# A change to a kernel

A Trainium2 kernel in raw Bass. Each change is traced through the code before it is run; then its result is given, and at the end why.

## The inputs

From the reference program:

~~~python
D_MODEL = 1024
BATCH = 1
SEQ = 256
DEPTH = 2
EPS = 1e-6
D_FF = -(-8 * D_MODEL // (3 * 256)) * 256
POOL_WINDOWS = (2, 4, 8, 16)
POOL_WIDTH = D_MODEL // 2
POOL_GROUP = POOL_WIDTH // len(POOL_WINDOWS)
HGRN_HEADS = 4
HGRN_DK = 128
HGRN_DV = (D_MODEL // 2) // HGRN_HEADS
HGRN_CHUNK = 64
HGRN_KW = HGRN_HEADS * HGRN_DK
HGRN_VW = HGRN_HEADS * HGRN_DV
HYB_IN = POOL_WIDTH + 2 * HGRN_KW + 2 * HGRN_VW
HYB_OUT = POOL_WIDTH + HGRN_VW
DIL_GROUPS = ((128, 1), (512, 4), (2048, 16))
ATT_HEADS_PER_GROUP = 8
ATT_HEAD_DIM = 64
ATT_GROUP_WIDTH = ATT_HEADS_PER_GROUP * ATT_HEAD_DIM
N_ATT_HEADS = len(DIL_GROUPS) * ATT_HEADS_PER_GROUP
ATT_QKV = 3 * len(DIL_GROUPS) * ATT_GROUP_WIDTH
ATT_OUT = ATT_GROUP_WIDTH
REL_BUCKETS = 32
REL_MAX_DIST = 2048
N_HYB = (DEPTH + 1) // 2
N_ATT = DEPTH // 2
HEAD_DIM = 128
BLOCK = 128
GRID_W = 64
NEG_INF = -1e30
RET_HEADS = D_MODEL // 256
RET_DK = 128
RET_DV = 256
RET_CHUNK = 128
RET_THETA = 10000.0
SWA_KV_HEADS = 2
def setup_inputs(seed=0):
    out = dict(first_inputs(seed))
    for name, value in second_inputs(seed + 1).items():
        if name != "x":
            out[name + "_2"] = value
    return out
def setup_inputs(seed=0):
    import zlib
    import numpy as np
    out = dict(_drawn_inputs(seed))
    spreads = {}
    factors = {'ret_norm_2': 4.264,
     'swa_q_norm_2': 8.0,
     'swa_k_norm_2': 8.0,
     'swa_sink_2': 8.0,
     'ax_q_norm_2': 8.0,
     'ax_k_norm_2': 8.0}
    for name, (base, spread) in spreads.items():
        noise = np.random.default_rng([zlib.crc32(name.encode()), seed]).standard_normal(out[name].shape)
        drawn = base * np.exp(spread * noise) if base else spread * noise
        out[name] = __import__('jax').numpy.asarray(drawn.astype(out[name].dtype))
    for name, factor in factors.items():
        out[name] = (out[name] * factor).astype(out[name].dtype)
    return out
~~~

## The kernel

This version passes the check below. Parts that the changes do not touch are left out, as marked.

~~~python
from contextlib import ExitStack
import concourse.bass as bass
from concourse import mybir
F32 = mybir.dt.float32
F32R = mybir.dt.float32r
ALU = mybir.AluOpType
ACT = mybir.ActivationFunctionType
AX = mybir.AxisListType.X
P = 128
S = 256
D = 1024
KD = D // P
# ... lines 13 to 27 left out
PHASES = [("hyb_in", 10), ("hyb_out", 4), ("ffn0", 3 * NG1), ("qkv", 18), ("att_out", 2), ("ffn1", 3 * NG1),
          ("even_in", 18), ("even_out", 8), ("mlp0", 2 * NG2), ("odd_in", 6), ("odd_out", 4), ("mlp1", 2 * NG2)]
# ... lines 30 to 37 left out
BLOCK0 = {"hyb_in": 0, "qkv": 5, "even_in": 14, "odd_in": 23}
Y_DONE = [2 * FIRST[_name] for _name in ("ffn0", "qkv", "ffn1", "even_in", "mlp0", "odd_in", "mlp1")] + [HALVES]
COLS, _n = {}, 0
for _name, _k in [("c", 8), ("g_pre", 32), ("b_shift", 32), ("b_scale", 32), ("g_two", 32), ("pool_scale", 4),
                  ("lb", 4), ("hgrn_norm", 1), ("ret_norm", 8), ("swa_q", 1), ("swa_k", 1), ("ax_q", 1), ("ax_k", 1)]:
    COLS[_name] = _n
    _n += _k
NCOLS = _n
# ... lines 46 to 49 left out
proj_free
gate_ready hid_ready hhid_hi hhid_lo
mrelu mhid mhid_hi mhid_lo
band_in lb_step lb_act pool_d pool_dc pool_y pool_yc
# ... lines 54 to 63 stand in the diff
    with ExitStack() as ctx:
        s = {name: ctx.enter_context(nc.semaphore(name)) for name in SEMS}
        raw_in = [s[f"raw_in{i}"] for i in range(RAW)]
        ada_in = [s["ada_in0"], s["ada_in1"]]
        bias_in = [s["bias_in0"], s["bias_in1"], s["bias_in2"]]
        def sb(stack, name, shape, dt=F32):
            return stack.enter_context(nc.sbuf_tensor(name, shape, dt))
        ps = ctx.enter_context(nc.psum_tensor("ps", [P, 8, 512], F32))
# ... lines 72 to 79 left out
        cols = sb(ctx, "cols", [P, NCOLS])
# ... lines 81 to 87 left out
        with ExitStack() as first:
# ... lines 89 to 92 left out
            with ExitStack() as r:
                xn1 = sb(r, "xn1", [P, 2, D])
                h321 = sb(r, "h321", [P, 2, 512])
                vtab = sb(r, "vtab", [33, 24 + 8])
# ... lines 97 to 136 left out
        with ExitStack() as r:
            f3 = sb(r, "f3", [P, 26, S])
            tok3 = sb(r, "tok3", [P, 2, 1280])
            sq3 = sb(r, "sq3", [P, 2, 512])
            rs3 = sb(r, "rs3", [P, 2, 512])
# ... lines 142 to 148 stand in the diff
            prob3 = sb(r, "prob3", [P, 3, 512])
            pt3 = sb(r, "pt3", [P, 2, 512])
            yhi3 = sb(r, "yhi3", [P, 8, S], F32R)
# ... lines 152 to 156 left out
        def col(name, i=0, n=1):
            return cols[:, COLS[name] + i:COLS[name] + i + n]
# ... lines 159 to 164 left out
        def bcast(ap, n):
            return ap.unsqueeze(1).to_broadcast([ap.shape[0], n, ap.shape[1]])
        def row_of(ap, n):
# ... lines 168 to 174 stand in the diff
            if b < 14:
                return 2 * (b % 3)
            return 4 + 2 * ((b - (14 if b < 23 else 23)) % 2)
# ... lines 178 to 196 left out
        def splits_after(j, k):
            if j == 0:
                return [(k + 1) // 2] if k in (1, 3, 5) else []
            at = (3, 7) if j % 2 == 0 else (7, 7)
            return [next_halves(j)[i] for i in range(2) if at[i] == k]
# ... lines 202 to 259 left out
        def _(sp):
# ... lines 261 to 312 left out
            proj(FIRST["even_in"], t["w_in_even_2"][0], EVEN)
# ... lines 314 to 316 left out
            load(FIRST["odd_in"], 0, src_up(t["w_in_odd_2"][0], ODD_K))
            proj(FIRST["odd_in"] + 1, t["w_in_odd_2"][0], ODD_Q)
            load(FIRST["odd_in"] + 5, 0, src_up(t["w_in_odd_2"][0], ODD_V))
# ... lines 320 to 322 left out
            for i in range(4):
                tt, c = i // 2, slice((i % 2) * 512, (i % 2 + 1) * 512)
# ... lines 325 to 328 left out
        def _(pool):
# ... lines 330 to 369 left out
                              [[1, P], [DH * VLEN_DIL, DG], [1, S]])
                pool.dma_start(dbias[:, h % 2, :, :], src).then_inc(DL_BIAS[h % 2], 16)
# ... lines 372 to 378 stand in the diff
                if h >= 3:
                    pool.wait_ge(s["sw_z"], 2 * (h - 2))
                src = bass.AP(t["vec_swa"].tensor, t["vec_swa"].offset + h * VLEN_SWA, [[1, P], [1, 3 * P]])
# ... lines 382 to 388 stand in the diff
            def split(H, it=0):
                if isinstance(it, int) and H >= HALVES:
# ... lines 391 to 397 left out
            def evac(b, done, kind, dst, f, tok, it=0, per=0):
                act.wait_ge(s["pe_used"], done + 12 * it)
                pair = pair_of(b)
                if kind == "B":
                    out = f[:, bass.ds(dst + per * it, 4), :].rearrange("p a (i t) -> p a i t", i=2)
                    A.copy(out, unpaired(flat(pair), 4)).then_inc(s["proj_free"], 1)
                elif kind == "A":
                    A.copy(tok[:, :, dst:dst + 512].rearrange("p a (i t) -> p a i t", i=2),
                           unpaired(flat(pair), 2)).then_inc(s["proj_free"], 1)
                else:
                    A.copy(f[:, dst[0]:dst[0] + 2, :].rearrange("p a (i t) -> p a i t", i=2),
                           unpaired(ps[:, pair, :], 2))
                    A.copy(tok[:, :, dst[1]:dst[1] + 256].rearrange("p a (i t) -> p a i t", i=2),
                           unpaired(ps[:, pair + 1, :], 2)) \
                        .then_inc(s["proj_free"], 1)
            def proj(name, blocks, f, tok, at=0, it=0, per=0, last=None):
                for b, (kind, _, dst) in enumerate(blocks):
                    for q in range(4):
                        if b == last and q == 3:
                            evac(BLOCK0[name] + at + b, 2 * FIRST[name] + 4 * (at + b + 1), kind, dst, f, tok, it, per)
                        split(2 * (FIRST[name] + 2 * (at + b)) + 4 + q, it)
                    if b != last:
                        evac(BLOCK0[name] + at + b, 2 * FIRST[name] + 4 * (at + b + 1), kind, dst, f, tok, it, per)
# ... lines 421 to 432 left out
            def square_y(p, i):
                c = slice((i % 2) * 512, (i % 2 + 1) * 512)
# ... lines 435 to 437 left out
            def square_x(j, i):
                c = slice((i % 2) * 512, (i % 2 + 1) * 512)
# ... lines 440 to 442 left out
            def root(dst, half, total, sem_mean, n, sem_root):
                act.wait_ge(s[sem_mean], n)
                small_n[0] += 1
                A.activation(dst, half, ACT.Ln, bias=total, scale=1.0 / D).then_inc(s["act_step"], 1)
# ... lines 447 to 542 left out
            act.dma_start(cols[:, :], t["cols"]).then_inc(s["cols_in"], 16)
            act.dma_start(ident[:, :], t["ident"]).then_inc(s["const_in"], 16)
            act.dma_start(vtab[:, :], t["vtab"]).then_inc(s["const_in"], 16)
# ... lines 546 to 575 left out
            for b in range(3):
                proj("hyb_in", HYB[b:b + 1], f1, tok1, b)
                if b == 1:
                    act.wait_ge(s["proj_free"], 2)
# ... lines 580 to 595 left out
            act.wait_ge(s["proj_free"], 3)
# ... lines 597 to 635 left out
            act.wait_ge(s["proj_free"], 5)
# ... lines 637 to 705 left out
            f3l = f3[:, :, :].rearrange("p a b -> p (a b)")
# ... lines 707 to 711 left out
            def sw_square(i):
                act.wait_ge(s["proj_free"], 15 + (i + 1) // 2)
                if i >= 2:
                    act.wait_ge(s["nr_ssq"], i - 1)
                A.activation(sq3[:, i % 2, :], f3l[:, SWA_CHUNKS[i]:SWA_CHUNKS[i] + 512], ACT.Square) \
                    .then_inc(s["nr_sq"], 1)
            def sw_root(i):
                act.wait_ge(s["nr_ssq"], i + 1)
                if i >= 2:
                    act.wait_ge(s["nr_done"], i - 1)
                rsqrt(rs3[:, i % 2, :], ps[:, SWA_SSQ_BANK[i], :], 1.0 / P, s["nr_ln"], i + 1, s["nr_r"])
            def sw_khi(i):
                act.wait_ge(s["nr_done"], i + 1)
                A.copy(qkhi[:, i, :], f3l[:, SWA_CHUNKS[i]:SWA_CHUNKS[i] + 512]).then_inc(s["qkv_hi"], 1)
            def sw_exp(h):
                act.wait_ge(s["sw_z"], 2 * h + 2)
                for u in range(2):
                    p = prob3[:, h % 3, u * S:(u + 1) * S]
                    A.activation(p, p, ACT.Exp, scale=-1.0, bias=small[:, 0, 2 * h + u:2 * h + u + 1],
                                 accum_out=small[:, 1, 2 * h + u:2 * h + u + 1]).then_inc(s["sw_e"], 1)
                A.activation(small[:, 3, 2 * h:2 * h + 2], small[:, 0, 2 * h:2 * h + 2], ACT.Exp,
                             bias=sinkt[:, h:h + 1]).then_inc(s["sw_sink"], 1)
            def sw_copy(h):
                act.wait_ge(s["sw_t"], h + 1)
                if h >= 2:
                    act.wait_ge(s["sw_o"], h - 1)
                A.copy(pt3[:, h % 2, :], ps[:, 2, :]).then_inc(s["sw_tc"], 1)
            def sw_yhi(i):
                act.wait_ge(s["sw_o"], 2 * i + 2)
# ... lines 741 to 754 left out
            def ret_hi(h):
                act.wait_ge(s["rt_g"], h + 1)
                A.copy(hhi[:, 2 * h:2 * h + 2, :].rearrange("p a b -> p (a b)"),
                       f3l[:, 2048 + 512 * h:2560 + 512 * h]).then_inc(s["rt_hi"], 1)
# ... lines 759 to 860 left out
            act.wait_ge(s["proj_free"], 23)
# ... lines 862 to 881 left out
            def ax_square(i):
                act.wait_ge(s["proj_free"], 24 + (i + 1) // 2)
                if i >= 2:
                    act.wait_ge(s["ax_ssq"], i - 1)
                A.activation(sq3[:, i % 2, :], f3l[:, AX_CHUNKS[i]:AX_CHUNKS[i] + 512], ACT.Square) \
                    .then_inc(s["ax_sq"], 1)
            def ax_root(i):
                act.wait_ge(s["ax_ssq"], i + 1)
                if i >= 2:
                    act.wait_ge(s["ax_done"], i - 1)
                rsqrt(rs3[:, i % 2, :], ps[:, AX_SSQ_BANK[i], :], 1.0 / P, s["ax_ln"], i + 1, s["ax_r"])
            def ax_hi(i):
                act.wait_ge(s["ax_roped"], i + 1)
                A.copy(qkhi[:, i, :], f3l[:, AX_CHUNKS[i]:AX_CHUNKS[i] + 512]).then_inc(s["ax_khi"], 1)
            def ax_exp(h):
                act.wait_ge(s["ax_z"], h + 1)
                if h >= 3:
                    act.wait_ge(s["ax_t"], h - 2)
                for u in range(2):
                    A.activation(prob3[:, h % 3, u * S:(u + 1) * S], ps[:, h % 2, u * S:(u + 1) * S], ACT.Exp,
                                 bias=small[:, 0, 2 * h + u:2 * h + u + 1],
                                 accum_out=small[:, 1, 2 * h + u:2 * h + u + 1]).then_inc(s["ax_e"], 1)
            def ax_copy(h):
                act.wait_ge(s["ax_t"], h + 1)
                if h >= 2:
                    act.wait_ge(s["ax_o"], h - 1)
                A.copy(pt4[:, h % 2, :], ps[:, 2, :]).then_inc(s["ax_tc"], 1)
            def ax_yhi(i):
                act.wait_ge(s["ax_o"], 2 * i + 2)
                A.copy(y3[i], ps[:, 3, :]).then_inc(s["ax_hi"], 1)
# ... lines 912 to 914 left out
            A.copy(f3[:, 8:10, :].rearrange("p a (i t) -> p a i t", i=2), unpaired(ps[:, 4, :], 2)) \
                .then_inc(s["proj_free"], 1)
# ... lines 917 to 944 left out
            A.copy(tok3[:, :, 0:256].rearrange("p a (i t) -> p a i t", i=2), unpaired(ps[:, 7, :], 2)) \
                .then_inc(s["proj_free"], 1)
            act.wait_ge(s["ax_ssq"], 5)
            act.wait_ge(s["ax_done"], 3)
            A.activation(rs3[:, 0, :], ps[:, AX_SSQ_BANK[4], :], ACT.Ln, bias=eps[:, 0:1], scale=1.0 / P) \
                .then_inc(s["ax_ln"], 1)
# ... lines 951 to 953 left out
            act.wait_ge(s["ax_ln"], 5)
            A.activation(rs3[:, 0, :], rs3[:, 0, :], ACT.Exp, scale=-0.5).then_inc(s["ax_r"], 1)
# ... lines 956 to 981 left out
        def _(dve):
            V = nc.vector
            steps = [0]
            def link(ins):
                steps[0] += 1
                ins.then_inc(s["dve_step"], 1)
                dve.wait_ge(s["dve_step"], steps[0])
# ... lines 989 to 995 left out
            def ada_item(acc, b, n, k, it=0):
# ... lines 997 to 1002 left out
                else:
                    dve.wait_ge(s["ada_step"], 8 * b + k + 16 * it)
                    ins = V.scalar_tensor_tensor(out=out, in0=ada_ring[:, kh, kk, :], scalar=sc[:, k:k + 1],
# ... lines 1006 to 1010 left out
            def ada_first(a):
                dve.wait_ge(raw_in[a % RAW], 16 * (a // RAW + 1))
                mine = [kk for kk in range(4) if kk not in ada_direct(a)]
                for kk in mine:
# ... lines 1015 to 1018 left out
                    else:
                        ins = V.scalar_tensor_tensor(out=out, in0=w, scalar=sc[:, k:k + 1], in1=out, op0=ALU.mult,
# ... lines 1021 to 1036 left out
            def gate_add(j, bank):
                dve.wait_ge(s["gates_sum"], j + 1)
                dve.wait_ge(s[f"wrow_in{j % 2}"], 16 * (j // 2 + 1))
                V.tensor_tensor(gg[:, j % 2, :], flat(bank), gg[:, j % 2, :], ALU.add).then_inc(s["gate_added"], 1)
            def gate_gain(j):
                dve.wait_ge(s["gate_added"], j + 1)
                dve.wait_ge(s["grow_in"], 16 * (j + 1))
                V.tensor_tensor(gg[:, j % 2, :], gg[:, j % 2, :], grow[:, :], ALU.mult).then_inc(s["gates_ready"], 1)
# ... lines 1045 to 1050 left out
            def mean_y(p, tt):
                dve.wait_ge(s["ssq_y"], 4 * p + 2 * tt + 1)
                V.tensor_scalar(small[:, 5, 5 + tt:6 + tt], stat[:, 2 * tt:2 * tt + 1], 1.0 / D, EPS, ALU.mult,
                                ALU.add).then_inc(s["mean_y"], 1)
            def mean_x(j, tt):
                dve.wait_ge(s["ssq_x"], 4 * j + 2 * tt + 1)
                V.tensor_scalar(small[:, 5, 7 + tt:8 + tt], stat[:, 4 + 2 * tt:5 + 2 * tt], 1.0 / D, EPS, ALU.mult,
                                ALU.add).then_inc(s["mean_x"], 1)
# ... lines 1059 to 1065 left out
            def update_x(p, tt):
                dve.wait_ge(s["root_y"], 2 * p + tt + 1)
                dve.wait_ge(s["y_gated"], 4 * p + 2 * tt + 2)
                for i in (2 * tt, 2 * tt + 1):
                    V.scalar_tensor_tensor(out=x[:, tt, cols_of(i)], in0=xn_of(p)[1][:, i % 2, :],
                                           scalar=r_y[:, tt:tt + 1], in1=x[:, tt, cols_of(i)], op0=ALU.mult,
                                           op1=ALU.add).then_inc(s["x_ready"], 1)
# ... lines 1073 to 1106 left out
            def pre(j):
                def shifted(k):
# ... lines 1109 to 1111 left out
                    V.tensor_scalar(h32_slot(j, k), turned_ps(j, k), scol[:, j, k:k + 1], shcol[:, j, k:k + 1],
                                    ALU.mult, ALU.add).then_inc(s["h32_ready"], 1)
                if j < 4:
                    shifted(1)
                for k in range(KD):
# ... lines 1117 to 1123 left out
                    else:
                        dve.wait_ge(s["hhi_ready"], 8 * j + bank_last(j, k) + 1)
                        V.scalar_tensor_tensor(out=lo, in0=turned_ps(j, k), scalar=scol[:, j, k:k + 1], in1=hi,
                                               op0=ALU.mult, op1=ALU.subtract).then_inc(s["hlo_ready"], 1)
# ... lines 1128 to 1192 left out
            link(V.tensor_scalar(col("ax_q"), col("ax_q"), HEAD_SCALE, None, ALU.mult))
# ... lines 1194 to 1211 left out
            V.tensor_scalar(lbt[:, 4:8], lbt[:, 0:4], -1.0, 1.0, ALU.mult, ALU.add).then_inc(s["lb_done"], 1)
# ... lines 1213 to 1224 left out
            V.tensor_tensor(QG, fl[:, 0:1024], fl[:, 1024:2048], ALU.mult).then_inc(s["hg_prep"], 1)
# ... lines 1226 to 1235 left out
            def level(lv):
# ... lines 1237 to 1248 left out
                V.tensor_tensor(tot[1][:, 0:nb], t3[:, :, 0], t3[:, :, 1], ALU.mult).then_inc(s["hg_step"], 1)
# ... lines 1250 to 1269 left out
            for c in range(2):
# ... lines 1271 to 1275 left out
                V.tensor_tensor(yv, yv, fl[:, 2048 + 512 * c:2560 + 512 * c], ALU.mult).then_inc(s["hg_fin"], 1)
# ... lines 1277 to 1321 left out
            def dl_norm(p):
                dve.wait_ge(s["dl_o"], p + 1)
                V.tensor_tensor(yd, ps[:, 2, 0:S], pt2[:, 18 * P:20 * P], ALU.mult).then_inc(s["dl_y"], 1)
# ... lines 1325 to 1356 left out
            f3l = f3[:, :, :].rearrange("p a b -> p (a b)")
            f3rl = f3r[:, :, :].rearrange("p a b -> p (a b)")
            HE, HX = 2 * FIRST["even_in"], 2 * FIRST["even_out"]
            def next_split(b, q):
                split(HE + 4 * b + 4 + q)
            def sw_norm(i):
                dve.wait_ge(s["nr_r"], i + 1)
                f = f3l[:, SWA_CHUNKS[i]:SWA_CHUNKS[i] + 512]
                V.scalar_tensor_tensor(out=f, in0=f, scalar=col("swa_q" if i else "swa_k"), in1=rs3[:, i % 2, :],
                                       op0=ALU.mult, op1=ALU.mult).then_inc(s["nr_done"], 1)
            def sw_klo(i):
                dve.wait_ge(s["qkv_hi"], i + 1)
                c = slice(SWA_CHUNKS[i], SWA_CHUNKS[i] + 512)
                V.tensor_tensor(f3rl[:, c], f3l[:, c], qkhi[:, i, :].bitcast(F32), ALU.subtract) \
                    .then_inc(s["qkv_lo"], 1)
            def sw_scores(h):
# ... lines 1373 to 1377 left out
                for u in range(2):
                    win = bass.AP(full.tensor, full.offset + 3 * P - 1 - u * P, [list(full.ap[0]), [-1, S]])
                    V.tensor_tensor_reduce(out=prob3[:, h % 3, u * S:(u + 1) * S], in0=ps[:, h % 2, u * S:(u + 1) * S],
                                           in1=win, scale=-1.0, scalar=nsink[:, h:h + 1], op0=ALU.add, op1=ALU.min,
                                           accum_out=small[:, 0, 2 * h + u:2 * h + u + 1]).then_inc(s["sw_z"], 1)
            def sw_divide(h):
                l = small[:, 1, 2 * h:2 * h + 2]
                dve.wait_ge(s["sw_e"], 2 * h + 2)
                dve.wait_ge(s["sw_sink"], h + 1)
                link(V.tensor_tensor(l, l, small[:, 3, 2 * h:2 * h + 2], ALU.add))
                link(V.reciprocal(small[:, 4, 2 * h:2 * h + 2], l))
                for u in range(2):
                    p = prob3[:, h % 3, u * S:(u + 1) * S]
                    ins = V.tensor_scalar(p, p, small[:, 4, 2 * h + u:2 * h + u + 1], None, ALU.mult)
                ins.then_inc(s["sw_pn"], 1)
            def sw_ylo(i):
                dve.wait_ge(s["sw_hi"], i + 1)
                V.tensor_tensor(ylo3[:, 2 * i:2 * i + 2, :].rearrange("p a b -> p (a b)"), ps[:, 3, :],
                                yhi3[:, 2 * i:2 * i + 2, :].rearrange("p a b -> p (a b)").bitcast(F32),
                                ALU.subtract).then_inc(s["sw_lo"], 1)
            def decay_of(h):
                dve.wait_ge(s["dec_step"], 3)
                V.tensor_scalar(decay[:, h, :], dist[:, 0, :], lgam[:, 0, h:h + 1], None, ALU.mult) \
                    .then_inc(s["dec_step"], 1)
                dve.wait_ge(s["dec_step"], 4 + 2 * h)
# ... lines 1403 to 1417 stand in the diff
                dve.wait_ge(s["sw_t"], 8)
                if h >= 2:
                    dve.wait_ge(s["rt_o"], h - 1)
                V.scalar_tensor_tensor(out=prob3[:, h % 2, :], in0=ps[:, h % 2, :], scalar=HEAD_SCALE,
                                       in1=decay[:, h, :], op0=ALU.mult, op1=ALU.mult).then_inc(s["rt_p"], 1)
            def ret_norm(h):
                dve.wait_ge(s["rt_r"], h + 1)
                for c in range(2):
                    V.scalar_tensor_tensor(out=f3l[:, 4096 + 512 * h + c * S:4096 + 512 * h + (c + 1) * S],
                                           in0=ps[:, 2, c * S:(c + 1) * S],
                                           scalar=col("ret_norm", 2 * h + c),
                                           in1=rs3[:, h % 2, 0:S], op0=ALU.mult, op1=ALU.mult).then_inc(s["rt_y"], 1)
            def ret_gate(h):
                dve.wait_ge(s["rt_sig"], h + 1)
                dve.wait_ge(s["rt_y"], 2 * h + 2)
                g = f3l[:, 2048 + 512 * h:2560 + 512 * h]
                V.tensor_tensor(g, g, f3l[:, 4096 + 512 * h:4608 + 512 * h], ALU.mult).then_inc(s["rt_g"], 1)
            def ret_lo(h):
                dve.wait_ge(s["rt_hi"], h + 1)
                V.tensor_tensor(hlo[:, 2 * h:2 * h + 2, :].rearrange("p a b -> p (a b)"),
                                f3l[:, 2048 + 512 * h:2560 + 512 * h],
                                hhi[:, 2 * h:2 * h + 2, :].rearrange("p a b -> p (a b)").bitcast(F32),
# ... lines 1440 to 1446 stand in the diff
            next_split(0, 2)
            next_split(0, 3)
# ... lines 1449 to 1553 left out
            def ax_norm(i):
                dve.wait_ge(s["ax_r"], i + 1)
                f = f3l[:, AX_CHUNKS[i]:AX_CHUNKS[i] + 512]
                V.scalar_tensor_tensor(out=f, in0=f, scalar=col("ax_q" if i else "ax_k"), in1=rs3[:, i % 2, :],
# ... lines 1558 to 1569 stand in the diff
                V.tensor_tensor(f3rl[:, c], f3l[:, c], qkhi[:, i, :].bitcast(F32), ALU.subtract) \
                    .then_inc(s["ax_klo"], 1)
            def ax_max(h):
                dve.wait_ge(s["ax_s"], h + 1)
                V.tensor_reduce(small[:, 0, 2 * h:2 * h + 2], ps[:, h % 2, :].rearrange("p (u s) -> p u s", u=2), AX,
                                ALU.max, negate=True).then_inc(s["ax_z"], 1)
            def ax_divide(h):
                dve.wait_ge(s["ax_e"], 2 * h + 2)
                link(V.reciprocal(small[:, 4, 2 * h:2 * h + 2], small[:, 1, 2 * h:2 * h + 2]))
                for u in range(2):
                    p = prob3[:, h % 3, u * S:(u + 1) * S]
                    ins = V.tensor_scalar(p, p, small[:, 4, 2 * h + u:2 * h + u + 1], None, ALU.mult)
                ins.then_inc(s["ax_pn"], 1)
            def ax_ylo(i):
                dve.wait_ge(s["ax_hi"], i + 1)
                V.tensor_tensor(hlo[:, 2 * i:2 * i + 2, :].rearrange("p a b -> p (a b)"), ps[:, 3, :],
                                hhi[:, 2 * i:2 * i + 2, :].rearrange("p a b -> p (a b)").bitcast(F32),
                                ALU.subtract).then_inc(s["ax_lo"], 1)
# ... lines 1588 to 1594 stand in the diff
            split(H0 + 8)
            ax_klo(0)
            split(H0 + 9)
# ... lines 1598 to 1602 left out
            ax_klo(1)
            ax_rope(2)
            ax_max(0)
            ax_klo(2)
# ... lines 1607 to 1618 left out
            ax_klo(3)
# ... lines 1620 to 1627 left out
            ax_klo(4)
# ... lines 1629 to 1647 left out
        def _(pe):
            def mm(out, lhsT, rhs, first=True, last=True):
                return pe.matmul(out, lhsT, rhs, start=first, stop=last, skip_group_check=True)
            def three(out, stat_hi, stat_lo, mov_hi, mov_lo, first, last):
                mm(out, stat_hi, mov_hi, first, False)
                mm(out, stat_hi, mov_lo, False, False)
# ... lines 1654 to 1659 left out
            def half(H, it, k):
# ... lines 1661 to 1664 left out
            def proj(name, blocks, at=0, it=0, j=None):
                for i, (kind, _, _) in enumerate(blocks):
# ... lines 1667 to 1669 left out
                    if b >= 3:
                        pe.wait_ge(s["proj_free"], free_for(b) + 3 * it)
# ... lines 1672 to 1830 left out
            mm(ps[0:8, 7, :], vtab[:, 24:32], voh[:, 3 * VLEN_DIL:]).then_inc(s["vec_dil"], 1)
# ... lines 1832 to 1846 left out
            pe.wait_ge(s["proj_free"], 1)
# ... lines 1848 to 1855 left out
            def level_scores(lv):
# ... lines 1857 to 1864 left out
                if lv == NM - 1:
                    pe.wait_ge(s["proj_free"], 4)
# ... lines 1867 to 1875 left out
            for i in range(8):
                b = 3 + i // 4
                if i % 4 == 0:
                    pe.wait_ge(s["proj_free"], b - 2)
# ... lines 1880 to 1887 left out
            pe.wait_ge(s["proj_free"], 5)
# ... lines 1889 to 1932 left out
            pe.wait_ge(s["proj_free"], 12)
# ... lines 1934 to 1950 left out
            def dl_turn(p, i):
                n = 5 * p + i
                pe.wait_ge(s["dl_e"], 4 * p + (2 if i < 2 else 4))
                if n < 2:
                    pe.wait_ge(s["proj_free"], 14 if n else 10)
# ... lines 1956 to 1992 left out
            pe.wait_ge(s["proj_free"], 11)
            for q in range(4):
                proj_half("A", pair_of(13), HV + q, q)
                if q == 1:
                    pe.wait_ge(s["proj_free"], 13)
# ... lines 1998 to 2024 left out
            f3l = f3[:, :, :].rearrange("p a b -> p (a b)")
            HE, HX = 2 * FIRST["even_in"], 2 * FIRST["even_out"]
            def even_half(b, q):
                if q == 0:
                    pe.wait_ge(s["proj_free"], free_for(14 + b))
                proj_half(EVEN[b][0], pair_of(14 + b), HE + 4 * b + q, q)
            def sw_sums(i):
                pe.wait_ge(s["nr_sq"], i + 1)
                if i >= 3:
                    pe.wait_ge(s["sw_tc"], i - 2)
                if i == 4:
                    pe.wait_ge(s["nr_r"], 4)
                mm(ps[:, SWA_SSQ_BANK[i], :], ones[:, :], sq3[:, i % 2, :]).then_inc(s["nr_ssq"], 1)
            def sw_scores(h):
# ... lines 2039 to 2041 left out
                else:
                    pe.wait_ge(s["nr_r"], 2 + h)
                kh = qkhi[:, 0, (h // 4) * S:(h // 4 + 1) * S]
                qh = qkhi[:, 1 + h // 2, (h % 2) * S:(h % 2 + 1) * S]
                for u in range(2):
                    q = slice((1 - u) * P, (2 - u) * P)
# ... lines 2048 to 2050 left out
            def sw_turn(h):
                pe.wait_ge(s["sw_pn"], h + 1)
                if h:
                    pe.wait_ge(s["sw_tc"], h)
                    pe.wait_ge(s["nr_r"], min(h, 2) + 3)
# ... lines 2056 to 2060 left out
            def sw_values(h):
                pe.wait_ge(s["sw_tc"], h + 1)
                if h and h % 2 == 0:
                    pe.wait_ge(s["sw_lo"], h // 2)
                a = 1024 + (h // 4) * P
                for st in range(2):
# ... lines 2067 to 2081 stand in the diff
                    pe.wait_ge(s["rt_p"], h - 1)
                for i in range(2):
                    m = mm(ps[:, h % 2, i * S:(i + 1) * S], f3[:, 4 + h, i * P:(i + 1) * P], f3[:, h, :])
                m.then_inc(s["rt_s"], 1)
            def ret_out(h):
# ... lines 2087 to 2089 left out
                for c in range(2):
                    for i in range(2):
                        m = mm(ps[:, 2, c * S:(c + 1) * S], tok3[:, i, h * S + c * P:h * S + (c + 1) * P],
                               prob3[:, h % 2, i * S:(i + 1) * S], i == 0, i == 1)
                m.then_inc(s["rt_o"], 1)
            def ret_sums(h):
# ... lines 2096 to 2098 left out
                for c in range(2):
                    m = mm(ps[:, 3, 0:S], ones[:, :], sq3[:, h % 2, c * S:(c + 1) * S], c == 0, c == 1)
                m.then_inc(s["rt_ssq"], 1)
            def even_out(e):
                hi, lo = (yhi3, ylo3) if e < 8 else (hhi, hlo)
                c = e % 8 // 2
                pe.wait_ge(s["sw_lo" if e < 8 else "rt_lo"], c + 1)
                if e == 0:
                    pe.wait_ge(s["proj_free"], 23)
                down_half(HX + e, 0, hi[:, 2 * c:2 * c + 2, :], lo[:, 2 * c:2 * c + 2, :], e % 2, e == 0)
            proj("even_in", EVEN[0:1], 0, j=4)
# ... lines 2110 to 2156 left out
            even_half(6, 1)
            sw_values(6)
            even_half(6, 2)
# ... lines 2160 to 2170 stand in the diff
            ret_scores(0)
            even_half(8, 0)
            ret_scores(1)
# ... lines 2174 to 2196 left out
            mlp(FIRST["mlp0"], 0, 5, 4)
            turn(6, 6)
            HI, HO = 2 * FIRST["odd_in"], 2 * FIRST["odd_out"]
# ... lines 2200 to 2217 stand in the diff
                    q = slice((1 - u) * P, (2 - u) * P)
                    m = three(ps[:, h % 2, u * S:(u + 1) * S], qh[:, q], f3r[:, h, q],
                              kh, f3r[:, 8 + h // 4, :], u == 0, u == 1)
                m.then_inc(s["ax_s"], 1)
            def ax_turn(h):
# ... lines 2223 to 2230 stand in the diff
                                         prob3[:, h % 3, u * S + st * P:u * S + (st + 1) * P], ident[:, :])
# ... lines 2232 to 2240 stand in the diff
                    m = mm(ps[:, 3, (h % 2) * S:(h % 2 + 1) * S], tok3[:, st, a:a + P],
                           pt4[:, h % 2, st * S:(st + 1) * S], st == 0, st == 1)
                m.then_inc(s["ax_o"], 1)
            def ax_out(i, tokens=(0, 1), last=True):
                pe.wait_ge(s["ax_lo"], i // 2 + 1)
# ... lines 2246 to 2248 left out
            def value_part(h, parts):
                wh, wl = half(HI + 10 + h, 0, 4)
                for kk in parts:
                    k = 4 * h + kk
                    for tt in range(2):
                        ts = slice(tt * P, (tt + 1) * P)
# ... lines 2255 to 2258 left out
            up(HI, 0, 4, 6)
            pe.wait_ge(s["proj_free"], free_for(24))
            proj_half("B", 6, HI + 2, 0)
# ... lines 2262 to 2280 stand in the diff
            ax_scores(1)
            proj_half("B", 4, HI + 9, 3, parts=(1,))
            pe.wait_ge(s["proj_free"], 25)
# ... lines 2284 to 2290 left out
            value_part(1, (2, 3))
            ax_sums(4)
            ax_turn(2)
# ... lines 2294 to 2306 stand in the diff
            ax_turn(4)
            ax_out(2)
# ... lines 2309 to 2321 left out
            pe.wait_ge(s["ax_lo"], 4)
# ... lines 2323 to 2325 left out
def constants():
    import numpy as np
    f = np.float32
    s_, t_ = np.arange(S)[:, None], np.arange(S)[None, :]
    out = {"ident": np.eye(P, dtype=f)}
    band = np.zeros((P, 2, 4, S), f)
    for g, win in enumerate((2, 4, 8, 16)):
        m = ((s_ <= t_) & (s_ > t_ - win)) / np.minimum(t_ + 1, win) - (s_ == t_)
        band[:, :, g, :] = m.astype(f).reshape(2, P, S).transpose(1, 0, 2)
    out["band"] = band.reshape(P, 2048)
    a, b = np.arange(P)[:, None], np.arange(P)[None, :]
    masks = [a == b] + [(a // (2 * m) == b // (2 * m)) & (a // m % 2 == 0) & (b // m % 2 == 1)
                        for m in (1, 2, 4, 8, 16, 32, 64)]
    out["masks"] = np.stack(masks, 1).astype(f)
    voh = np.zeros((33, 3 * VLEN_DIL + VLEN_SWA), f)
    voh[32] = NEG
    rel = 127 - np.arange(VLEN_DIL)
    dist = -rel
    df = np.maximum(dist, 1).astype(f)
    large = 16 + (np.log(df / f(16)) / f(np.log(2048 / 16)) * f(16)).astype(np.int32)
    bucket = np.where(dist < 16, dist, np.minimum(large, 31))
    for g, (win, dil) in enumerate(((128, 1), (512, 4), (2048, 16))):
        ok = (dist >= 0) & (dist % dil == 0) & (dist // dil <= win // dil) & (dist < S)
        i = np.nonzero(ok)[0]
        voh[bucket[i], g * VLEN_DIL + i] = 1
        voh[32, g * VLEN_DIL + i] = 0
    rel = 255 - np.arange(VLEN_SWA)
    n = np.abs(rel)
    nf = np.maximum(n, 1).astype(f)
    large = 8 + (np.log(nf / f(8)) / f(np.log(128 / 8)) * f(8)).astype(np.int32)
    bucket = np.where(rel > 0, 16, 0) + np.where(n < 8, n, np.minimum(large, 15))
    i = np.nonzero(n <= 128)[0]
# ... lines 2358 to 2360 left out
    d = (t_ - s_).astype(f).reshape(2, P, S).transpose(1, 0, 2)
    out["dist"] = np.stack([np.maximum(d, 0), np.maximum(-d, 0)], 1).reshape(P, 2, 512)
# ... lines 2363 to 2384 stand in the diff
    b = np.asarray(v["ada_b"]).reshape(4, 3, D)
    parts = {
        "c": c(v["c"]), "g_pre": c(v["norm_pre"]), "b_shift": c(b[:, 0]), "b_scale": c(b[:, 1]),
# ... lines 2388 to 2399 stand in the diff
def kernel(**inputs):
    import numpy as np
# ... lines 2402 to 2404 left out
    arrays = {name: np.ascontiguousarray(inputs[name]) for name in DIRECT}
# ... lines 2406 to 2408 left out
    for name, a in arrays.items():
        t[name] = nc.dram_tensor(f"in_{name}", a.shape, mybir.dt.from_np(a.dtype), kind="ExternalInput").ap()
# ... lines 2411 to 2416 left out
~~~

## The check

Each version is built for the chip and then run in the instruction-level simulator with its race detector on. The run must end, and the outputs must be finite and agree with the reference within bounds. A version can fail by a data race, a semaphore race, a deadlock, NaN or inf, wrong values, a read of memory that it has not written, or a refusal by the build. The simulator fills memory that was never written with NaN and refuses most reads of bytes that still belong to an earlier tile.

## Change 1, to the kernel above

~~~diff
--- before.py
+++ after.py
@@ -54,10 +54,10 @@
 sig_ready hg_prep hg_scores hg_masked hg_merged hg_step hg_copied hg_o hg_sq hg_ssq hg_r hg_ln hg_fin hyb_hi hyb_lo
 vec_dil vec_dil_c vec_out vec_swa
 bias_in0 bias_in1 bias_in2 dl_bias0 dl_bias1 dl_s0 dl_s dl_z dl_e dl_t dl_tc dl_td dl_o dl_r dl_y dl_yhi dl_ylo gate_added
-even_in nr_sq nr_ssq nr_ln nr_r nr_done rp_rot rp_done
+even_in nr_sq nr_ssq nr_ln nr_r nr_done rp_done
 dec_step dec_ready rt_sig rt_g rt_s rt_p rt_o rt_sq rt_ssq rt_ln rt_r rt_y rt_hi rt_lo
 sw_s sw_z sw_e sw_pn sw_t sw_tc sw_tl sw_o qkv_hi qkv_lo sw_sink sw_hi sw_lo
-ax_sq ax_ssq ax_ln ax_r ax_done ax_rot ax_roped ax_khi ax_klo ax_s ax_z ax_e ax_pn ax_t ax_tc ax_o ax_hi ax_lo
+ax_sq ax_ssq ax_ln ax_r ax_done ax_roped ax_khi ax_klo ax_s ax_z ax_e ax_pn ax_t ax_tc ax_o ax_hi ax_lo
 out_done dve_step act_step one_ready
 """.split()
 def program(nc, t):
@@ -142,7 +142,6 @@
             dist = sb(r, "dist", [P, 2, 512])
             decay = sb(r, "decay", [P, HL, 512])
             rope = sb(r, "rope", [P, 2, S])
-            rotm = sb(r, "rotm", [P, P])
             lgam = sb(r, "lgam", [P, 4, 8])
             sinkt = sb(r, "sinkt", [P, 8])
             sbias = sb(r, "sbias", [P, 3, 3 * P])
@@ -168,7 +167,7 @@
             return bass.AP(ap.tensor, ap.offset, [[0, P], [1, n]])
         SWA_CHUNKS = [24 * S] + [16 * S + 512 * i for i in range(4)]
         AX_CHUNKS = [8 * S] + [512 * i for i in range(4)]
-        AX_SSQ_BANK, AX_ROT_BANK = (0, 0, 1, 6, 4), (1, 2, 3, 0, 1)
+        AX_SSQ_BANK = (0, 0, 1, 6, 4)
         def pair_of(b):
             if b in (12, 13):
                 return (6, 1)[b - 12]
@@ -372,7 +371,6 @@
             pool.wait_ge(s["hlo_ready"], 8 * 5)
             pool.dma_start(dist[:, :, :], t["dist"]).then_inc(s["even_in"], 16)
             pool.dma_start(rope[:, :, :], t["rope_ret"]).then_inc(s["even_in"], 16)
-            pool.dma_start(rotm[:, :], t["rot_ret"]).then_inc(s["even_in"], 16)
             pool.dma_start(lgam[:, 0, :], row_of(t["ret_decay_logit_2"], 8)).then_inc(s["even_in"], 16)
             pool.dma_start(sinkt[:, :], row_of(t["swa_sink_2"], 8)).then_inc(s["even_in"], 16)
             for h in range(8):
@@ -382,7 +380,6 @@
                 pool.dma_start(sbias[:, h % 3, :], src).then_inc(bias_in[h % 3], 16)
             pool.wait_ge(s["hlo_ready"], 8 * 7)
             pool.dma_start(rope[:, :, :], t["rope_ax"]).then_inc(s["even_in"], 16)
-            pool.dma_start(rotm[:, :], t["rot_ax"]).then_inc(s["even_in"], 16)
         @block.scalar
         def _(act):
             A = nc.scalar
@@ -1403,15 +1400,20 @@
                 V.scalar_tensor_tensor(out=decay[:, h, :], in0=dist[:, 1, :], scalar=lgam[:, 0, 4 + h:5 + h],
                                        in1=decay[:, h, :], op0=ALU.mult, op1=ALU.add) \
                     .then_inc(s["dec_step"], 1)
+            def rotate(f):
+                r, c = [pt3[:, i, :].rearrange("p (a b) -> p a b", a=2) for i in range(2)]
+                for to, at in ((slice(0, 64), slice(64, P)), (slice(64, P), slice(0, 64))):
+                    V.tensor_tensor(r[to], f[at], bcast(rope[at, 1, :], 2), ALU.mult)
+                link(V.tensor_tensor(c, f, bcast(rope[:, 0, :], 2), ALU.mult))
+                return V.tensor_tensor(f, c, r, ALU.add)
             def ret_rope(i):
                 f = f3l[:, 512 * i:512 * i + 512].rearrange("p (a b) -> p a b", a=2)
-                r = pt3[:, i % 2, :].rearrange("p (a b) -> p a b", a=2)
-                dve.wait_ge(s["rp_rot"], i + 1)
-                dve.wait_ge(s["sw_o"], 8)
-                V.tensor_tensor(f, f, bcast(rope[:, 0, :], 2), ALU.mult)
-                link(V.tensor_tensor(r, ps[:, i, :].rearrange("p (a b) -> p a b", a=2), bcast(rope[:, 1, :], 2),
-                                     ALU.mult))
-                V.tensor_tensor(f, f, r, ALU.add).then_inc(s["rp_done"], 1)
+                dve.wait_ge(s["proj_free"], 20 + i // 2)
+                if i:
+                    dve.wait_ge(s["rp_done"], i)
+                else:
+                    dve.wait_ge(s["sw_o"], 8)
+                rotate(f).then_inc(s["rp_done"], 1)
             def ret_scores(h):
                 dve.wait_ge(s["rt_s"], h + 1)
                 dve.wait_ge(s["dec_ready"], 2 + h)
@@ -1440,7 +1442,7 @@
                                 ALU.subtract).then_inc(s["rt_lo"], 1)
             next_split(0, 0)
             next_split(0, 1)
-            dve.wait_ge(s["even_in"], 16 * 5)
+            dve.wait_ge(s["even_in"], 16 * 4)
             V.tensor_scalar(nsink[:, :], sinkt[:, :], -1.0, None, ALU.mult)
             link(V.tensor_scalar(lgam[:, 2, :], lgam[:, 0, :], -1.0, None, ALU.mult))
             V.tensor_tensor(lgam[:, 1, :], lgam[:, 0, :], lgam[:, 2, :], ALU.min).then_inc(s["dec_step"], 1)
@@ -1558,12 +1560,10 @@
                                        op0=ALU.mult, op1=ALU.mult).then_inc(s["ax_done"], 1)
             def ax_rope(i):
                 f = f3l[:, AX_CHUNKS[i]:AX_CHUNKS[i] + 512].rearrange("p (a b) -> p a b", a=2)
-                r = pt3[:, i % 2, :].rearrange("p (a b) -> p a b", a=2)
-                dve.wait_ge(s["ax_rot"], i + 1)
-                V.tensor_tensor(f, f, bcast(rope[:, 0, :], 2), ALU.mult)
-                link(V.tensor_tensor(r, ps[:, AX_ROT_BANK[i], :].rearrange("p (a b) -> p a b", a=2),
-                                     bcast(rope[:, 1, :], 2), ALU.mult))
-                V.tensor_tensor(f, f, r, ALU.add).then_inc(s["ax_roped"], 1)
+                dve.wait_ge(s["ax_done"], i + 1)
+                if i:
+                    dve.wait_ge(s["ax_roped"], i)
+                rotate(f).then_inc(s["ax_roped"], 1)
             def ax_klo(i):
                 dve.wait_ge(s["ax_khi"], i + 1)
                 c = slice(AX_CHUNKS[i], AX_CHUNKS[i] + 512)
@@ -1588,7 +1588,7 @@
             split(H0 + 4)
             split(H0 + 5)
             split(H0 + 6)
-            dve.wait_ge(s["even_in"], 16 * 7)
+            dve.wait_ge(s["even_in"], 16 * 5)
             ax_norm(0)
             split(H0 + 7)
             ax_rope(0)
@@ -2067,15 +2067,6 @@
                     m = mm(ps[:, 3, (h % 2) * S:(h % 2 + 1) * S], tok3[:, st, a:a + P],
                            pt3[:, h % 2, st * S:(st + 1) * S], st == 0, st == 1)
                 m.then_inc(s["sw_o"], 1)
-            def ret_rotate(i):
-                pe.wait_ge(s["proj_free"], 20 + i // 2)
-                if i < 2:
-                    pe.wait_ge(s["sw_e"], 2 * (6 + i) + 2)
-                elif i == 2:
-                    pe.wait_ge(s["sw_tc"], 8)
-                else:
-                    pe.wait_ge(s["sw_lo"], 4)
-                mm(ps[:, i, :], rotm[:, :], f3l[:, 512 * i:512 * i + 512]).then_inc(s["rp_rot"], 1)
             def ret_scores(h):
                 pe.wait_ge(s["rp_done"], 4)
                 if h >= 2:
@@ -2160,11 +2151,7 @@
             sw_turn(7)
             even_half(6, 3)
             sw_values(7)
-            ret_rotate(0)
-            ret_rotate(1)
             even_half(7, 0)
-            ret_rotate(2)
-            ret_rotate(3)
             even_half(7, 1)
             even_half(7, 2)
             even_half(7, 3)
@@ -2200,18 +2187,12 @@
             def ax_sums(i):
                 pe.wait_ge(s["ax_sq"], i + 1)
                 mm(ps[:, AX_SSQ_BANK[i], :], ones[:, :], sq3[:, i % 2, :]).then_inc(s["ax_ssq"], 1)
-            def ax_rotate(i):
-                pe.wait_ge(s["ax_done"], i + 1)
-                c = slice(AX_CHUNKS[i], AX_CHUNKS[i] + 512)
-                mm(ps[:, AX_ROT_BANK[i], :], rotm[:, :], f3l[:, c]).then_inc(s["ax_rot"], 1)
             def ax_scores(h):
                 pe.wait_ge(s["ax_klo"], 2 + h // 2)
                 if h < 2:
                     pe.wait_ge(s["ax_r"], 2 + h)
                 else:
                     pe.wait_ge(s["ax_e"], 2 * h - 2)
-                if 4 <= h < 6:
-                    pe.wait_ge(s["ax_roped"], h)
                 kh = qkhi[:, 0, (h // 4) * S:(h // 4 + 1) * S]
                 qh = qkhi[:, 1 + h // 2, (h % 2) * S:(h % 2 + 1) * S]
                 for u in range(2):
@@ -2223,8 +2204,6 @@
                 pe.wait_ge(s["ax_pn"], h + 1)
                 if h:
                     pe.wait_ge(s["ax_tc"], h)
-                else:
-                    pe.wait_ge(s["ax_roped"], 2)
                 for u in range(2):
                     for st in range(2):
                         m = pe.transpose(ps[:, 2, st * S + (1 - u) * P:st * S + (2 - u) * P],
@@ -2232,9 +2211,7 @@
                 m.then_inc(s["ax_t"], 1)
             def ax_values(h):
                 pe.wait_ge(s["ax_tc"], h + 1)
-                if h == 0:
-                    pe.wait_ge(s["ax_roped"], 3)
-                elif h % 2 == 0:
+                if h and h % 2 == 0:
                     pe.wait_ge(s["ax_lo"], h // 2)
                 a = (h // 4) * P
                 for st in range(2):
@@ -2262,19 +2239,14 @@
             proj_half("B", 6, HI + 3, 1)
             ax_sums(0)
             proj_half("B", 6, HI + 4, 2)
-            pe.wait_ge(s["even_in"], 16 * 7)
-            ax_rotate(0)
             proj_half("B", 6, HI + 5, 3)
             pe.wait_ge(s["proj_free"], free_for(25))
             proj_half("B", 4, HI + 6, 0)
             ax_sums(1)
-            pe.wait_ge(s["ax_roped"], 1)
             ax_sums(2)
             proj_half("B", 4, HI + 7, 1, parts=(0,))
-            ax_rotate(1)
             proj_half("B", 4, HI + 7, 1, parts=(1,))
             proj_half("B", 4, HI + 8, 2, parts=(0,))
-            ax_rotate(2)
             proj_half("B", 4, HI + 8, 2, parts=(1,))
             ax_scores(0)
             proj_half("B", 4, HI + 9, 3, parts=(0,))
@@ -2294,13 +2266,11 @@
             pe.wait_ge(s["proj_free"], 27)
             ax_values(0)
             ax_values(1)
-            ax_rotate(3)
             pe.wait_ge(s["ax_ln"], 5)
             ax_out(0)
             ax_values(2)
             ax_scores(4)
             ax_turn(3)
-            ax_rotate(4)
             ax_out(1)
             ax_values(3)
             ax_scores(5)
@@ -2363,22 +2333,18 @@
     def angles(pos, dim):
         inv = f(10000.0) ** (-np.arange(0, dim, 2, dtype=f) / f(dim))
         return (pos.astype(f)[:, None] * inv[None, :]).astype(f).T
-    def rotation(half):
-        r = np.zeros((P, P), f)
-        for j in range(P):
-            low = j % (2 * half) < half
-            r[j + half if low else j - half, j] = -1 if low else 1
-        return r
+    sign = np.where(np.arange(P) < 64, f(1), f(-1))[:, None]
     a = np.concatenate([angles(np.arange(S), P)] * 2)
-    out["rope_ret"] = np.stack([np.cos(a), np.sin(a)], 1)
-    out["rot_ret"] = rotation(64)
+    out["rope_ret"] = np.stack([np.cos(a), np.sin(a) * sign], 1)
     ar, ac = angles(np.arange(S) // 64, 64), angles(np.arange(S) % 64, 64)
-    a = np.concatenate([ar, ar, ac, ac])
-    out["rope_ax"] = np.stack([np.cos(a), np.sin(a)], 1)
-    out["rot_ax"] = rotation(32)
+    a = np.concatenate([ar, ac, ar, ac])
+    out["rope_ax"] = np.stack([np.cos(a), np.sin(a) * sign], 1)
     return {k: np.ascontiguousarray(v) for k, v in out.items()}
 def layout(v):
     import numpy as np
+    def halves_apart(a):
+        a = np.asarray(a)
+        return a.reshape(a.shape[:-1] + (-1, 2, 2, 32)).swapaxes(-3, -2).reshape(a.shape)
     def c(a):
         a = np.asarray(a).reshape(-1, P)
         return a.T
@@ -2388,12 +2354,14 @@
         "g_two": c(np.stack([v["norm_mix_2"][0], v["norm_mlp_2"][0], v["norm_mix_2"][1], v["norm_mlp_2"][1]])),
         "pool_scale": c(v["pool_scale"]), "lb": c(v["hgrn_lb_logits"]), "hgrn_norm": c(v["hgrn_out_norm"]),
         "ret_norm": c(v["ret_norm_2"]), "swa_q": c(v["swa_q_norm_2"]), "swa_k": c(v["swa_k_norm_2"]),
-        "ax_q": c(v["ax_q_norm_2"]), "ax_k": c(v["ax_k_norm_2"]),
+        "ax_q": c(halves_apart(v["ax_q_norm_2"])), "ax_k": c(halves_apart(v["ax_k_norm_2"])),
     }
     cols = np.concatenate([parts[name] for name in COLS], 1)
     tables = np.concatenate([np.asarray(v["rel_bias"]), np.asarray(v["t5_table_2"])], 1)
     vtab = np.concatenate([tables, np.ones((1, 32), tables.dtype)], 0)
-    return {"cols": np.ascontiguousarray(cols), "vtab": np.ascontiguousarray(vtab)}
+    w = np.array(v["w_in_odd_2"])
+    w[..., :1280] = halves_apart(w[..., :1280])
+    return {"cols": np.ascontiguousarray(cols), "vtab": np.ascontiguousarray(vtab), "w_in_odd_2": w}
 DIRECT = ["x", "ada_w", "ada_b", "norm_post", "ffn_w_in", "ffn_w_out", "hyb_w_in", "hyb_w_out", "pool_w", "att_w_qkv",
           "att_w_out", "w_in_even_2", "w_out_even_2", "ret_decay_logit_2", "swa_sink_2", "w_in_odd_2", "w_out_odd_2",
           "w_mlp_up_2", "w_mlp_down_2"]
~~~

### Trace

1. Hunks in order.
 - SEMS drops `rp_rot` and `ax_rot`.
 - `rotm` (512 bytes per partition) goes.
 - `AX_ROT_BANK` goes; it was banks 1, 2, 3, 0, 1.
 - Pool queue: two `rotm` DMAs go, so `even_in` gets 4 increments of 16, then 1.
 - DVE: new `rotate(f)` with r = `pt3[:,0]`, c = `pt3[:,1]`; `ret_rope` waits `proj_free`, `rp_done`, `sw_o`.
 - DVE: the `even_in` waits become 16*4 and 16*5; `ax_rope` waits `ax_done` and `ax_roped`.
 - PE: `ret_rotate`, `ax_rotate` and their calls go, with waits on `even_in`, `sw_e`, `sw_tc`, `sw_lo` and `ax_roped`.
 - Host: signed sine tables, reordered `rope_ax`, and `halves_apart` on ax gains and 1280 columns of `w_in_odd_2`.

2. `even_in`. The first group is now dist, rope, lgam, sinkt: 64, equal to 16*4. The fifth DMA sits behind `hlo_ready` 56, and the late wait is 80 = 16*5. The first wait therefore cannot be met by the fifth DMA in place of one of the first four. Could rope_ax land while `ret_rope` still reads rope? `hlo_ready` 56 needs splits of j = 6, which DVE makes for odd_in after the even phase; DVE is strict FIFO. Another reader of these tiles, `sw_exp` with sinkt, waits `sw_z`, which DVE gives after its own wait. Any `even_in` wait inside left-out ACT lines cannot be seen.

3. Legality of `rotate`. First trip: out `r[0:64]`, inputs `f[64:128]` and `rope[64:128,1,:]`. Second: out `r[64:128]`, inputs at 0. Do two SBUF inputs start in different quadrants, the hang that the Trainium skill describes on its VectorE page? No: both start at 64, or both at 0. Only the output quadrant differs. Shapes are [64,2,256] on all three; `bcast` takes 64 from `ap.shape[0]`. All operands are in SBUF at 4 bytes.

4. Same-engine hazards. The two r writes have no semaphore; c is linked. Then `V.tensor_tensor(f, c, r, ALU.add)` reads both. Is r safe? The skill's VectorE page says that a read after write needs a semaphore or one intervening DVE op. The link waits for the completion of c, which is behind both r writes in a strict FIFO, so the r data has landed. f is read by three ops and written only by the add after the link. Next trip: i = 1 waits `rp_done` 1, i = 3 waits 3, so the add's reads of r and c are over before r is overwritten. ax: i = 4 waits `ax_roped` 4. RAW of f after `ax_norm(i)` is closed by `ax_done` i+1.

5. `pt3` against its old users. `ret_rope(0)` now writes both slots at once. ACT writes them in `sw_copy`, PE reads them in `sw_values`; `sw_o` 8 covers all eight reads. Later ropes inherit it by program order. Ax attention uses `pt4`, whose copies already ran beside `ax_rope` in both pt3 slots.

6. Inputs of `ret_rope`. `proj_free` 20 + i//2 gives 20, 20, 21, 21, the very counts that `ret_rotate` used, so chunks 0..3 have been evacuated by ACT. Can DVE now deadlock? The old `rp_rot` i+1 implied the same `proj_free` and a later PE position; every new wait is implied by the old one. `sw_o` 8 is old.

7. Banks in the even phase after removing `ret_rotate`. PE's `ret_scores(0)` writes bank 0 after `rp_done` 4. That follows `sw_o` 8, hence `sw_tc` 8, `sw_pn`, `sw_e` and `sw_z`: readers of banks 0, 1 and 2 are done. Bank 3: `ret_sums` writes it, `sw_ylo(3)` reads it, and the wait on `sw_lo` 4 was in `ret_rotate(3)`. Is it lost? In the old program DVE's `ret_rope(3)` needed `rp_rot` 4, which needed `sw_lo` 4, so `sw_ylo(3)` must stand before `ret_rope(3)` on DVE. FIFO then makes `rp_done` 4 imply `sw_lo` 4. The ret writes to bank 3 come after `ret_scores(0)` on PE. Closed. `even_half(7)` uses banks 6 and 7 with its own `free_for` wait.

8. Bank 0 in the odd phase: `ax_sums(0)` and `ax_sums(1)` both write bank 0, and ACT's `ax_root(0)` reads it between them. The old barrier on PE was `ax_rotate(0)`, waiting `ax_done` 1. Now PE has only `ax_sq` 2. Does that imply the read? `ax_square(1)` waits `proj_free` 25, the evacuation of block 24 by ACT, which needs PE's HI+5. In the old PE order HI+5 stood after `ax_rotate(0)`, so after `ax_done` 1, so after `ax_root(0)`. ACT is FIFO: had `ax_root(0)` stood behind the evacuation of block 24, the old kernel would have hung. So on ACT the order is root(0), evacuation, square(1), and `ax_sq` 2 follows the read of bank 0. Closed on every schedule.

9. Bank 1: `ax_sums(2)` formerly waited `ax_roped` 1 only because rotation 0 was there; that tenant is gone. `ax_scores(0)` on bank 0 waits `ax_r` 2, after root(1); `ax_scores(1)` on bank 1 waits `ax_r` 3. h = 4 waits `ax_e` 6, so exp(2) has read bank 0. Its `ax_klo` 4 follows `ax_khi` 4 and `ax_roped` 4, so q chunk 3 is rotated. h = 6 waits `ax_e` 10 and `ax_klo` 5.

10. Banks 2 and 3: `ax_turn(0)` waited `ax_roped` 2 for rotation 1, `ax_values(0)` waited 3 for rotation 2; both tenants are gone. Earlier tenants belong to the mlp and turn phases, consumed before odd_in's activations exist. Bank 6 for sums(3) follows `proj_free` 25; bank 4 for sums(4) follows `ax_sq` 5, hence `proj_free` 26. The `ax_ln` 5 wait before `ax_out(0)` remains.

11. Signs. Old ret: out[j] = -f[j+64] for j < 64, +f[j-64] above. New: r[0:64] = f[64:128] times -sin, r[64:128] = f[0:64] times +sin, and the angles repeat every 64 rows. Equal.

12. Axial order. `halves_apart` turns (axis, half, 32) into (half, axis, 32): rows r-low, c-low, r-high, c-high. `a = [ar, ac, ar, ac]` matches, with partners 64 apart as `rotate` assumes. Gains have the same permutation, the sum of squares does not care, and scores contract q and k permuted alike. 1280 = 10 heads of 128: 8 of q and 2 of k, while v's 256 columns stay. That q and k come first is in left-out lines. All stays float32.

13. Does the permuted weight reach DRAM? `arrays` is first filled from `DIRECT`, and `layout` returns the same key. The merge is in lines 2406 to 2408 or near; a later update would win. Those lines are left out, so this stays a small risk.

14. Weighing: no fault follows from the printed lines. The riskiest new access is the second bank 0 write in `ax_sums(1)`, closed by `act.wait_ge(s["proj_free"], 24 + (i + 1) // 2)` with ACT's FIFO order. Remaining risks are the merge order of `w_in_odd_2` and unseen waits. The forecast is a pass.

Verdict before the run: it passes the check (chance of passing: 86 in 100).

### Result

The version passed the check. It also gave the right result on a Trainium2 chip.

## Why change 1 passed

A near version failed with a data race:

~~~text
RaceCondition: Single-core race (core 0)
WRITE(f3) without proper synchronization with prior op READ(f3) which is DVE instruction #793, but this WRITE is only synchronized with DVE instructions through #788.
Prior Instruction I-4281 : DVE TensorTensor wait:S[sw_o]>=8 out=[dt.float32@pt3_set:[[1024, 64], [1, 512]]] in=[dt.float32@f3_set+425984:[[6656, 64], [1, 512]], dt.float32@rope_set+33024:[[512, 64], [0, 2], [1, 256]]] op=AluOpType.mult 
Current Instruction I-4283 : DVE TensorTensor out=[dt.float32@f3_set:[[6656, 128], [1, 512]]] in=[dt.float32@f3_set:[[6656, 128], [1, 512]], dt.float32@rope_set:[[512, 128], [0, 2], [1, 256]]] op=AluOpType.mult  update:S[dve_step]++1
~~~

From that version to this one:

~~~diff
--- before.py
+++ after.py
@@ -1401,15 +1401,18 @@
                                        in1=decay[:, h, :], op0=ALU.mult, op1=ALU.add) \
                     .then_inc(s["dec_step"], 1)
-            def rotate(f, r):
+            def rotate(f):
+                r, c = [pt3[:, i, :].rearrange("p (a b) -> p a b", a=2) for i in range(2)]
                 for to, at in ((slice(0, 64), slice(64, P)), (slice(64, P), slice(0, 64))):
                     V.tensor_tensor(r[to], f[at], bcast(rope[at, 1, :], 2), ALU.mult)
-                link(V.tensor_tensor(f, f, bcast(rope[:, 0, :], 2), ALU.mult))
-                return V.tensor_tensor(f, f, r, ALU.add)
+                link(V.tensor_tensor(c, f, bcast(rope[:, 0, :], 2), ALU.mult))
+                return V.tensor_tensor(f, c, r, ALU.add)
             def ret_rope(i):
                 f = f3l[:, 512 * i:512 * i + 512].rearrange("p (a b) -> p a b", a=2)
-                r = pt3[:, i % 2, :].rearrange("p (a b) -> p a b", a=2)
                 dve.wait_ge(s["proj_free"], 20 + i // 2)
-                dve.wait_ge(s["sw_o"], 8)
-                rotate(f, r).then_inc(s["rp_done"], 1)
+                if i:
+                    dve.wait_ge(s["rp_done"], i)
+                else:
+                    dve.wait_ge(s["sw_o"], 8)
+                rotate(f).then_inc(s["rp_done"], 1)
             def ret_scores(h):
                 dve.wait_ge(s["rt_s"], h + 1)
@@ -1558,7 +1561,8 @@
             def ax_rope(i):
                 f = f3l[:, AX_CHUNKS[i]:AX_CHUNKS[i] + 512].rearrange("p (a b) -> p a b", a=2)
-                r = pt3[:, i % 2, :].rearrange("p (a b) -> p a b", a=2)
                 dve.wait_ge(s["ax_done"], i + 1)
-                rotate(f, r).then_inc(s["ax_roped"], 1)
+                if i:
+                    dve.wait_ge(s["ax_roped"], i)
+                rotate(f).then_inc(s["ax_roped"], 1)
             def ax_klo(i):
                 dve.wait_ge(s["ax_khi"], i + 1)
~~~

The easiest place to break is inside `rotate`. Two multiplies read the halves `f[at]`, and a full-width op follows. In the near version that op was `link(V.tensor_tensor(f, f, bcast(rope[:, 0, :], 2), ALU.mult))`. It overwrote `f` with no wait after the half reads.

The message names this pair. I-4281 reads f3 at +425984, which is 64 × 6656, so partition 64 of chunk 0. Its wait `sw_o`>=8 marks a `ret_rope`, since the near version has that wait on every trip, and chunk 0 makes it `ret_rope(0)`. I-4283 writes all 128 partitions of that chunk, synchronized with DVE only through #788, while the read is #793. The rule comes from the message: the checker does not take DVE queue order as ordering a later write behind an earlier read.

The passing line is `link(V.tensor_tensor(c, f, bcast(rope[:, 0, :], 2), ALU.mult))`. It writes only `c`, and the `dve_step` wait stands before `V.tensor_tensor(f, c, r, ALU.add)`, the only write of `f`. Since every trip now uses both `pt3` slots, the waits on `rp_done` i and `ax_roped` i hold the next trip's writes behind the previous add's reads. What happens with those waits alone removed is not run.

The trace in hindsight. The forecast was right. Step 4 decided it: `f` is read by three ops and written only after the link, and the waits `rp_done` i and `ax_roped` i free `r` and `c`. One clause is too wide: step 6 says that every new wait is implied by the old one, but `rp_rot` i+1 did not imply `rp_done` i. That wait cannot deadlock for another reason: it is met by the previous trip, which stands earlier in the same DVE queue. Steps 7 and 8 derive unprinted DVE and ACT order from the old kernel's waits. The recounts agree: `ax_square(1)` waits 25 and `ax_scores(4)` waits `ax_e` 6. Step 10 in part, step 12 (q and k columns first) and step 13 (merge of `w_in_odd_2`) rested on left-out lines. The pass settles the column order and the merge, since a wrong order in either would give wrong values. It also settles that no unseen wait used a removed semaphore or count.

To carry over. When a vector op reads partition halves of a tile that is then rewritten, check that a semaphore wait covering those reads, or an explicit drain, stands before the rewrite. When a scratch pair stops alternating by index, check for a wait on the previous trip's last reader.
